# A change to a kernel

A Trainium2 kernel in raw Bass. Each change is traced through the code before it is run; then its result is given, and at the end why.

## The inputs

From the reference program:

~~~python
D_MODEL = 1024
BATCH = 1
SEQ = 512
DEPTH = 1
N_META = 16
BLOCK = 128
LEAD_PAD = BLOCK - N_META
SB_HEAD_DIM = 64
SB_WIDTH = D_MODEL // 2
SB_HEADS = SB_WIDTH // SB_HEAD_DIM
HG_HEAD_DIM = 128
HG_WIDTH = D_MODEL - SB_WIDTH
HG_HEADS = HG_WIDTH // HG_HEAD_DIM
MIX_WIDTH = SB_WIDTH + HG_WIDTH
IN_SPLITS = [SB_WIDTH, SB_WIDTH, SB_WIDTH, HG_WIDTH, HG_WIDTH, HG_WIDTH, HG_WIDTH]
IN_PROJ_WIDTH = sum(IN_SPLITS)
N_GROUPS = 4
EXPERTS_PER_GROUP = 8
N_EXPERTS = N_GROUPS * EXPERTS_PER_GROUP
TOP_K_IN_GROUP = 2
EXPERT_FF = D_MODEL // 2
MOE_BLOCK = 128
EPS = 1e-6
CHUNK = 64
CONV_CH = D_MODEL
CONV_K = 31
D_INNER = 2 * D_MODEL
HEAD_DIM = 64
N_HEADS = D_INNER // HEAD_DIM
N_GROUPS_2 = 8
HEADS_PER_GROUP = N_HEADS // N_GROUPS_2
D_STATE = 128
SSM_CONV_K = 4
XBC_CH = D_INNER + 2 * N_GROUPS_2 * D_STATE
FFN_HIDDEN = ((8 * D_MODEL // 3 + 255) // 256) * 256
RMS_EPS = 1e-6
LN_EPS = 1e-5
OFF_Z = 2 * CONV_CH
OFF_XBC = OFF_Z + D_INNER
OFF_DT = OFF_XBC + XBC_CH
def setup_inputs(seed=0):
    out = dict(first_inputs(seed))
    for name, value in second_inputs(seed + 1).items():
        if name != "x":
            out[name + "_2"] = value
    return out
def setup_inputs(seed=0):
    import zlib
    import numpy as np
    out = dict(_drawn_inputs(seed))
    spreads = {}
    factors = {'b_router_group': 2.891,
     'b_router_expert': 4.405,
     'gate_b_2': 8.0,
     'glu_b_2': 5.987,
     'conv_dw_b_2': 3.212,
     'conv_ln_b_2': 6.348,
     'conv_pw_b_2': 3.91,
     'ssm_conv_b_2': 2.851}
    for name, (base, spread) in spreads.items():
        noise = np.random.default_rng([zlib.crc32(name.encode()), seed]).standard_normal(out[name].shape)
        drawn = base * np.exp(spread * noise) if base else spread * noise
        out[name] = jnp.asarray(drawn.astype(out[name].dtype))
    for name, factor in factors.items():
        out[name] = (out[name] * factor).astype(out[name].dtype)
    return out
~~~

## The kernel

This version passes the check below. Parts that the changes do not touch are left out, as marked.

~~~python
from contextlib import ExitStack
import concourse.bass as bass
from concourse import mybir
ALU = mybir.AluOpType
ACT = mybir.ActivationFunctionType
AX = mybir.AxisListType
F32 = mybir.dt.float32
F32R = mybir.dt.float32r
I32 = mybir.dt.int32
U32 = mybir.dt.uint32
P = 128
T = 512
NEVER = 2.0 ** 30
NT = T // P
D = 1024
KD = D // P
# ... lines 17 to 19 left out
UNIT = 2048
EPS = 1e-6
SB_HEADS, SB_DIM = 8, 64
HG_HEADS, HG_DIM = 4, 128
N_GROUPS, PER_GROUP, N_EXPERTS, FF = 4, 8, 32, 512
SLOTS = 64
OVER = (2 * T - 1) // SLOTS
NB = N_EXPERTS + OVER
CONV_K = 31
SSM_K = 4
# ... lines 30 to 53 left out
    VEC_ROWS.append(sum(n for _, n in _tile))
# ... lines 55 to 58 left out
def stage_a(nc, dram, g, sem, banks):
    h, cols, ident, ones, eps = g["h"], g["cols"], g["ident"], g["ones"], g["eps"]
    x_t = dram["x"][0].rearrange("(i p) d -> p i d", p=P)
    w_in = dram["w_in"][0].rearrange("(k p) c -> p k c", p=P)
    with ExitStack() as keep:
        def sb(name, shape, dt=F32, ctx=None):
            return (ctx or keep).enter_context(nc.sbuf_tensor(name, shape, dt))
# ... lines 66 to 83 left out
        with ExitStack() as tmp:
            hm = hv_nat[:, 0:2, :].rearrange("p i d -> p (i d)")
            gbc = hg_nat[:, 0:2, :].rearrange("p i d -> p (i d)")
            sq = sb("sq_a", [P, D], ctx=tmp)
            xn = [sb(f"xn_a{i}", [P, D], ctx=tmp) for i in range(2)]
            ssq, rt, rs = (sb(n, [P, NT + 1], ctx=tmp) for n in ("ssq_a", "rt_a", "rs_a"))
            aT_hi = sb("aT_hi", [P, KD, T + P], F32R, ctx=tmp)
            aT_lo = sb("aT_lo", [P, KD, T + P], F32R, ctx=tmp)
            raw = [g["mixed"][:, 2 * i:2 * i + 2, :].rearrange("p a d -> p (a d)") for i in range(2)]
# ... lines 93 to 103 left out
            units = []
# ... lines 105 to 158 left out
            def _(act):
# ... lines 160 to 179 left out
                for j, i in enumerate(TILES):
# ... lines 181 to 184 left out
                    nc.scalar.activation(sq[:, :], hm if i == NT else h[:, i, :], ACT.Square,
                                         accum_out=ssq[:, i:i + 1]).then_inc(s["ssq"], 1)
                    act.wait_ge(s["ssq"], j + 1)
                    nc.scalar.activation(rt[:, i:i + 1], ssq[:, i:i + 1], ACT.Sqrt, bias=eps[:, 0:1],
                                         scale=1.0 / D).then_inc(s["rt"], 1)
# ... lines 190 to 195 left out
                nc.scalar.activation(keep_r[:, 4:6, :], ones[:, :].unsqueeze(1).to_broadcast([P, 2, P]), ACT.Copy,
                                     scale=0.0)
                for t, tile in enumerate(VEC_TILES):
                    at = 0
# ... lines 200 to 202 left out
                def make_hi(u):
                    act.wait_ge(s_raw[u % 3], 16 * (u // 3 + 1))
                    if u >= 2:
                        act.wait_ge(s["wused"], u - 1)
                    nc.scalar.copy(whi[u % 2][:, :], raw[u % 3]).then_inc(s["whi"], 1)
# ... lines 208 to 250 left out
            def _(dve):
                nc.vector.memset(hm, 0.0).then_inc(s["hm0"], 1)
                def make_lo(u):
                    dve.wait_ge(s["whi"], u + 1)
                    if u >= 2:
                        dve.wait_ge(s["wused"], u - 1)
                    nc.vector.tensor_tensor(wlo[u % 2][:, :], raw[u % 3], whi[u % 2][:, :].bitcast(F32),
                                            ALU.subtract).then_inc(s["wlo"], 1)
# ... lines 259 to 305 left out
            def _(pe):
                def vectors():
                    pe.wait_ge(s["vec"], 16 * sum(len(t) for t in VEC_TILES))
                    at = 0
# ... lines 310 to 386 left out
        FROM = {2: 0, 3: 256, 1: 384, 0: 768}
# ... lines 388 to 390 left out
        with ExitStack() as tmp:
# ... lines 392 to 420 left out
            def _(pe):
                mm = nc.tensor.matmul
                def scores(n):
# ... lines 424 to 430 left out
                    for c in PIECES[j][0]:
                        at = FROM[c] - lo
# ... lines 433 to 453 left out
                def values(hd):
# ... lines 455 to 460 left out
                    for i in range(NT):
                        for c in range(i + 1):
                            at = FROM[c] + (i - c) * P
# ... lines 464 to 491 left out
            def _(act):
# ... lines 493 to 516 left out
                def forget(e):
                    nc.scalar.activation(hfT[:, e, :], hfT[:, e, :], ACT.Identity, bias=lb[:, e:e + 1],
                                         scale=omlb[:, e:e + 1]).then_inc(s["f"], 1)
# ... lines 520 to 540 left out
                for i in range(NT):
                    act.wait_ge(s["ossq"], i + 1)
                    nc.scalar.activation(ort[:, i, :], ossq[:, i, :], ACT.Sqrt, bias=eps[:, 0:1],
                                         scale=1.0 / SB_DIM).then_inc(s["ort"], 1)
            @block.gpsimd
            def _(pool):
                g["sweep"](pool)
                gp = nc.gpsimd
# ... lines 549 to 653 left out
        with ExitStack() as tmp:
# ... lines 655 to 659 left out
            ssq, rt, rs = (sb(n, [P, NT, HG_HEADS], ctx=tmp) for n in ("ssq_c", "rt_c", "rs_c"))
# ... lines 661 to 717 left out
            def _(dve):
# ... lines 719 to 763 left out
                for c in range(NT):
                    dve.wait_ge(s["rt"], c + 1)
                    V.reciprocal(rs[:, c, :], rt[:, c, :]).then_inc(s["rs"], 1)
                    dve.wait_ge(s["rs"], c + 1)
                    for e in range(HG_HEADS):
                        last = V.scalar_tensor_tensor(mixed[:, c, 512 + e * P:512 + e * P + P],
                                                      pall[:, (6 + c) % 8, e * P:e * P + P], rs[:, c, e:e + 1],
# ... lines 771 to 773 left out
            def _(act):
# ... lines 775 to 779 left out
                for c in range(NT):
                    act.wait_ge(s["os"], c + 1)
                    for e in range(HG_HEADS):
                        n = c * HG_HEADS + e
                        if n >= 1:
                            act.wait_ge(s["sq"], n)
                        nc.scalar.activation(sqo[:, :], pall[:, (6 + c) % 8, e * P:e * P + P], ACT.Square,
                                             accum_out=ssq[:, c, e:e + 1]).then_inc(s["sq"], 1)
                    act.wait_ge(s["sq"], (c + 1) * HG_HEADS)
                    nc.scalar.activation(rt[:, c, :], ssq[:, c, :], ACT.Sqrt, bias=eps[:, 0:1],
                                         scale=1.0 / HG_DIM).then_inc(s["rt"], 1)
            @block.gpsimd
            def _(pool):
                g["sweep"](pool)
# ... lines 794 to 813 stand in the diff
    w_gate = dram["w_expert_gate"][0].rearrange("e (p k) f -> p e (k f)", p=P)
    w_up = dram["w_expert_up"][0].rearrange("e (p k) f -> p e (k f)", p=P)
    w_down = dram["w_expert_down"][0].rearrange("e (k p) f -> p e k f", p=P)
    def unit_source(e, j):
        if j < 4:
            w = w_gate if j < 2 else w_up
            c = UNIT * (j % 2)
            return w[:, bass.ds(e, 1), c:c + UNIT].rearrange("p o f -> p (o f)")
        k = 2 * (j - 4)
        return w_down[:, bass.ds(e, 1), k:k + 2, :].rearrange("p o k f -> p (o k) f")
    def load(sp, j, of, slot=None):
        slot = j if slot is None else slot
        place = raw_e[slot] if j < 4 else raw_e[slot].rearrange("p (k c) -> p k c", k=2)
        sp.dma_start(place, unit_source(of, j)).then_inc(s_raw_e[slot], 16)
# ... lines 828 to 830 left out
    s = {n: sem("d_" + n) for n in (
        "gbc wr rb tr hi lo whi wlo wused out res ssq rt rs xn mtr mev log io lg mx pe gs v td "
        "cst tab pfx tabf rowx xg0").split()}
    s_raw = [sem(f"d_raw{i}") for i in range(3)]
    s_mrow = [sem(f"d_mrow{i}") for i in range(2)]
    E = N_EXPERTS
    with ExitStack() as tmp:
        def sb(name, shape, dt=F32):
# ... lines 839 to 849 stand in the diff
        gpad = sb("gpad", [P, NT, 8])
        gm, tv = sb("gm", [P, NT, 8]), sb("tv", [P, NT, 8])
        gi, ti = sb("gi", [P, NT, 8], U32), sb("ti", [P, NT, 8], U32)
        ngm, gsum, pg = sb("ngm", [P, NT]), sb("gsum", [P, NT]), sb("pg", [P, NT])
        gex = sb("gex", [P, NT, N_GROUPS])
# ... lines 855 to 863 left out
        blocks_i, nov, before = sb("blocks_i", [P, E], I32), sb("nov", [P, E + 1]), sb("before_d", [P, E + 1])
# ... lines 865 to 867 left out
        oexp = sb("oexp", [P, OVER])
# ... lines 869 to 881 left out
        block = tmp.enter_context(nc.Block())
        @block.sync
        def _(sp):
            def w_unit(u):
                n, half = divmod(u, 2)
                sp.dma_start(raw[u % 3].rearrange("p (k c) -> p k c", k=4),
# ... lines 888 to 894 stand in the diff
            sp.dma_start(rb[:, N_GROUPS:NR], dram["b_router_expert"]).then_inc(s["rb"], 16)
            for j in (3, 4):
                load(sp, j, 0)
            sp.wait_ge(s["wlo"], 1)
            w_unit(3)
            for j, free in ((1, 2), (2, 3), (0, 4)):
                sp.wait_ge(s["wlo"], free)
                load(sp, j, 0)
            for i in range(NT):
                sp.wait_ge(s["xn"], i + 1)
                sp.dma_start(m_rows[i * P:i * P + P, :], xn[i]).then_inc(s_mrow[i % 2], 16)
            sp.wait_ge(s["log"], NT)
            load(sp, 5, 0)
            for j in range(2):
                sp.wait_ge(s_e["glo"], j + 1)
                load(sp, j, 1)
# ... lines 911 to 913 left out
        def _(pool):
            g["sweep"](pool)
            gp = nc.gpsimd
            gp.iota(iota[:, :], [[1, SLOTS]], 0, 0, allow_small_or_imprecise_dtypes=True).then_inc(s["io"], 1)
            gp.iota(arow[:, :], [[P, 2 * NT]], 1, 1, allow_small_or_imprecise_dtypes=True).then_inc(s["io"], 1)
            gp.memset(gpad[:, :, :], -3.0e38).then_inc(s["io"], 1)
            gp.memset(nov[:, 0:1], 0.0).then_inc(s["io"], 1)
            gp.iota(steps_at[:, :, :], [[SCALE * SLOTS, OVER], [-SCALE * SLOTS, E]], SCALE * SLOTS * (E - 2), 0,
                    allow_small_or_imprecise_dtypes=True).then_inc(s["io"], 1)
            pool.wait_ge(s["ssq"], NT)
            gp.memset(xg[:, :], 0.0).then_inc(s["xg0"], 1)
# ... lines 925 to 930 left out
        def _(act):
            def make_hi(u):
                act.wait_ge(s_raw[u % 3], 16 * (u // 3 + 1))
                if u >= 2:
                    act.wait_ge(s["wused"], u - 1)
                nc.scalar.copy(whi[u % 2], raw[u % 3]).then_inc(s["whi"], 1)
            def mix_hi(k):
                act.wait_ge(s["tr"], k + 1)
                nc.scalar.activation(mixT_hi[:, k, :], banks[k], ACT.Copy, scale=gain(k)).then_inc(s["hi"], 1)
            def squares(i):
                act.wait_ge(s["res"], NT + i + 1)
                nc.scalar.activation(sq[:, :], h[:, i, :], ACT.Square, accum_out=ssq[:, i:i + 1]).then_inc(s["ssq"], 1)
                act.wait_ge(s["ssq"], i + 1)
                nc.scalar.activation(rt[:, i:i + 1], ssq[:, i:i + 1], ACT.Sqrt, bias=eps[:, 0:1],
                                     scale=1.0 / D).then_inc(s["rt"], 1)
# ... lines 946 to 952 left out
            def expert_hi(j):
                act.wait_ge(s_raw_e[j], 16)
                act.wait_ge(s["wused"], 4)
                nc.scalar.copy(whi_e[j], raw_e[j]).then_inc(s_e["ghi"], 1)
# ... lines 957 to 964 left out
            nc.scalar.activation(oha[:, NT, :], ones[:, 0:E], ACT.Copy, scale=0.0).then_inc(s["cst"], 1)
# ... lines 966 to 978 left out
            for i in range(NT):
                nc.scalar.activation(gex[:, i, :], gpad[:, i, 0:N_GROUPS], ACT.Exp, bias=ngm[:, i:i + 1],
                                     accum_out=gsum[:, i:i + 1]).then_inc(s["gs"], 1)
# ... lines 982 to 984 left out
        def _(dve):
            V = nc.vector
            def make_lo(u):
                dve.wait_ge(s["whi"], u + 1)
                if u >= 2:
                    dve.wait_ge(s["wused"], u - 1)
                V.tensor_tensor(wlo[u % 2], raw[u % 3], whi[u % 2].bitcast(F32), ALU.subtract).then_inc(s["wlo"], 1)
# ... lines 992 to 995 left out
            def residual(o):
# ... lines 997 to 999 left out
                V.tensor_tensor(hh, hh, banks[o], ALU.add).then_inc(s["res"], 1)
            def fanned(t):
                return t.rearrange("p (q k) -> p k q", k=KD)
            def normed(i):
                dve.wait_ge(s["rt"], i + 1)
# ... lines 1005 to 1011 stand in the diff
            for k in range(4):
                mix_lo(k)
            make_lo(0)
            for k in range(4, KD):
                mix_lo(k)
            make_lo(1)
            make_lo(2)
            for o in range(NT):
                residual(o)
            make_lo(3)
            dve.wait_ge(s["gbc"], 16)
            residual(4)
            residual(5)
            normed(0)
            residual(6)
            normed(1)
            residual(7)
            normed(2)
            normed(3)
# ... lines 1031 to 1064 left out
            V.tensor_tensor(oha[:, 0:NT, :], oh[:, 0, :, :], oh[:, 1, :, :], ALU.add).then_inc(s["v"], 1)
# ... lines 1066 to 1092 left out
            V.tensor_tensor(g["row_x"][0:SLOTS, :], txs[:, :], trow[:, :], ALU.add).then_inc(s["rowx"], 1)
# ... lines 1094 to 1100 left out
            step(V.tensor_tensor(g["gate"][0][:, :], trec[:, :], pg[:, :], ALU.mult))
            V.tensor_tensor(g["gate"][1][:, :], g["gate"][0][:, :], te[:, :], ALU.mult)
# ... lines 1103 to 1107 left out
        def _(pe):
            mm = nc.tensor.matmul
            def turn(i):
                pe.wait_ge(s["xn"], i + 1)
# ... lines 1112 to 1128 left out
            for k in range(KD):
                for i in range(NT):
                    last = nc.tensor.transpose(banks[k][:, i * P:i * P + P], mixed[:, i, k * P:k * P + P], ident[:, :])
                last.then_inc(s["tr"], 1)
# ... lines 1133 to 1172 left out
    with ExitStack() as tmp:
        def sb(name, shape, dt=F32):
            return tmp.enter_context(nc.sbuf_tensor(name, shape, dt))
        raw, whi, wlo = raw_e, whi_e, wlo_e
# ... lines 1177 to 1187 left out
        LATE = {(E - 2, 5): (E, 0), (E - 1, 4): (E, 1), (E - 1, 5): (E, 2)}
        def used(e, j):
            e, j = LATE.get((e, j), (e, j))
            return (s["gused"], 4 * e + j + 1) if j < 4 else (s["dused"], 2 * e + j - 3)
# ... lines 1192 to 1194 left out
        def made_lo(e, j):
            e, j = LATE.get((e, j), (e, j))
            return (s["glo"], 4 * e + j + 1) if j < 4 else (s["dlo"], 2 * e + j - 3)
# ... lines 1198 to 1201 left out
        block = tmp.enter_context(nc.Block(no_gpsimd_drain=True))
        @block.sync
        def _(sp):
            for e in range(E):
                for at, j in ((e + 1, 0), (e - 2, 5), (e + 1, 1), (e + 1, 2), (e + 1, 3), (e - 1, 4)):
                    if 1 <= at < E and (at, j) not in ((1, 0), (1, 1)):
                        sp.wait_ge(*made_lo(at - 1, j))
                        load(sp, j, at)
# ... lines 1210 to 1215 stand in the diff
                if 0 <= e < E:
                    sem_hi = made_hi(e, j)[0]
                    e, j = LATE.get((e, j), (e, j))
                    act.wait_ge(s_raw[j], 16 * e + 16)
                    if e >= 1:
                        act.wait_ge(*used(e - 1, j))
                    nc.scalar.copy(whi[j], raw[j]).then_inc(sem_hi, 1)
# ... lines 1223 to 1226 left out
            def gate_out(e):
                if e < E:
                    act.wait_ge(*used(e, 1))
                    if e >= 2:
                        act.wait_ge(s["comb"], e - 1)
                    nc.scalar.copy(gate_sb[e % 2], GATE).then_inc(s["gate"], 1)
            def up_out(e):
                if e < E:
                    act.wait_ge(*used(e, 3))
# ... lines 1236 to 1244 left out
            def h_hi(e):
                if 0 <= e < E:
                    act.wait_ge(s["hid"], e + 1)
                    if e >= 2:
                        act.wait_ge(*used(e - 2, 5))
                    nc.scalar.copy(hT_hi[e % 2][:, :, :], hidT[:, :].rearrange("p (k t) -> p k t", k=4)).then_inc(s["hhi"], 1)
            def y_out(e):
                if 0 <= e < E:
                    act.wait_ge(*used(e, 5))
# ... lines 1254 to 1270 left out
                hi(e - 1, 4)
            hi(E - 2, 5)
            silu(E - 1)
            y_out(E - 3)
            hi(E - 1, 4)
# ... lines 1276 to 1281 stand in the diff
            nc.vector.tensor_tensor(st2[:, :], ident[:, 0:SLOTS], ident[:, SLOTS:2 * SLOTS], ALU.add).then_inc(s["st2"], 1)
            def lo(e, j):
                if 0 <= e < E:
                    dve.wait_ge(*made_hi(e, j))
                    sem_lo = made_lo(e, j)[0]
                    e, j = LATE.get((e, j), (e, j))
                    nc.vector.tensor_tensor(wlo[j], raw[j], whi[j].bitcast(F32), ALU.subtract).then_inc(sem_lo, 1)
# ... lines 1289 to 1313 left out
                h_lo(e - 1)
                lo(e + 1, 3)
                lo(e - 1, 4)
            lo(E - 2, 5)
            hidden(E - 1)
# ... lines 1319 to 1324 stand in the diff
            def scatter(b):
                pool.indirect_dma_start(y_rows, bass.IndirectOffsetOnAxis(row_y[0:SLOTS, b:b + 1], 0), y[b % 2][0:SLOTS, :],
                                        None, bounds_check=2 * T - 1, oob_is_err=False).then_inc(s_ysc[b % 2], 16)
            for e in range(E + 3):
                if e + 1 < E:
# ... lines 1330 to 1337 left out
        def _(pe):
            mm = nc.tensor.matmul
            def x_turn(e):
# ... lines 1341 to 1343 left out
                for k in range(KD):
                    w = P if k == 0 else SLOTS
                    last = nc.tensor.transpose(XT[:, k * SLOTS:k * SLOTS + w], xg[0:w, k * P:k * P + P], ident[0:w, 0:w])
                last.then_inc(s["xt"], 1)
            def project(e, out, j0):
                x = xs[e % 2]
                for j in (j0, j0 + 1):
                    pe.wait_ge(*made_lo(e, j))
# ... lines 1352 to 1357 left out
            def combine(e):
                pe.wait_ge(s["gate"], e + 1)
# ... lines 1360 to 1367 left out
            def down(e):
# ... lines 1369 to 1371 left out
                for j in (4, 5):
                    pe.wait_ge(*made_lo(e, j))
                    for half in range(2):
                        for k in range(2):
                            kk = 2 * (j - 4) + k
                            c = slice(half * 512, half * 512 + 512)
                            at = LATE.get((e, j), (e, j))[1]
                            last = split_mm(nc, Y[half][0:SLOTS, :], hT_hi[e % 2][:, kk, :], hT_lo[e % 2][:, kk, :],
                                            k2(whi[at])[:, k, c], k2(wlo[at])[:, k, c], kk == 0, kk == 3)
                    last.then_inc(used(e, j)[0], 1)
            pe.wait_ge(s["st2"], 1)
            x_turn(0)
            for e in range(E + 2):
                if e < E:
                    pe.wait_ge(s["xlo"], e + 1)
                    if e >= 1:
                        pe.wait_ge(s["gate"], e)
# ... lines 1389 to 1402 left out
    s = {n: sem("o_" + n) for n in "xg0 w xg xt xc gu sg hid ht hc down y ysc".split()}
    g["gathers"] += [s["xg"], s["ysc"]]
    with ExitStack() as tmp:
        def sb(name, shape, dt=F32):
            return tmp.enter_context(nc.sbuf_tensor(name, shape, dt))
# ... lines 1408 to 1413 left out
        block = tmp.enter_context(nc.Block(no_gpsimd_drain=True))
# ... lines 1415 to 1434 left out
        def _(pool):
            g["sweep"](pool)
            n = pool.value_load(over_e[0:1, OVER:OVER + 1], min_val=0, max_val=OVER)
            with pool.If(n > 0):
# ... lines 1439 to 1448 left out
                pool.wait_ge(s["ysc"], 16 * OVER)
# ... lines 1450 to 1508 left out
class Weights:
    SLOTS = 2
    def __init__(self, nc, sem, sb, sources):
        self.nc, self.sources = nc, sources
        self.s_raw = [sem(f"w_raw{i}") for i in range(self.SLOTS)]
        self.s_hi, self.out = sem("w_hi"), sem("w_used")
        self.s_lo = [sem(f"w_lo{i}") for i in range(self.SLOTS)]
        self.raw = [sb(f"w_raw{i}", [P, UNIT]) for i in range(self.SLOTS)]
        self.hi = [sb(f"w_hi{i}", [P, UNIT], F32R) for i in range(self.SLOTS)]
        self.lo = [sb(f"w_lo{i}", [P, UNIT], F32R) for i in range(self.SLOTS)]
    def sems(self):
        return self.s_raw + self.s_lo + [self.s_hi, self.out]
    def load(self, sp, u):
        i = u % self.SLOTS
        if u >= len(self.sources):
            return
        if u >= self.SLOTS:
            sp.wait_ge(*self.made(u - self.SLOTS))
        for place, src in self.sources[u]:
            sp.dma_start(place(self.raw[i][:, :]), src).then_inc(self.s_raw[i], 16)
    def make_hi(self, act, u):
        i = u % self.SLOTS
        if u >= len(self.sources):
            return
        act.wait_ge(self.s_raw[i], 32 * (u // self.SLOTS + 1))
        if u >= self.SLOTS:
            act.wait_ge(self.out, 2 * (u - self.SLOTS + 1))
        self.nc.scalar.copy(self.hi[i][:, :], self.raw[i][:, :]).then_inc(self.s_hi, 1)
    def make_lo(self, eng, u, engine=None):
        i = u % self.SLOTS
        if u >= len(self.sources):
            return
        eng.wait_ge(self.s_hi, u + 1)
        (engine or self.nc.vector).tensor_tensor(self.lo[i][:, :], self.raw[i][:, :], self.hi[i][:, :].bitcast(F32),
                                                 ALU.subtract).then_inc(self.s_lo[i], 1)
    def made(self, u):
        return self.s_lo[u % self.SLOTS], u // self.SLOTS + 1
    def halves(self, u, k):
        return tuple(t[u % self.SLOTS][:, :].rearrange("p (k c) -> p k c", k=k) for t in (self.hi, self.lo))
# ... lines 1548 to 1555 left out
def rms_root(nc, act, s, n, src, sq, ssq, rt, eps):
    nc.scalar.activation(sq, src, ACT.Square, accum_out=ssq).then_inc(s["ssq"], 1)
    act.wait_ge(s["ssq"], n + 1)
    nc.scalar.activation(rt, ssq, ACT.Sqrt, bias=eps[:, 0:1], scale=1.0 / D).then_inc(s["rt"], 1)
def rms_scale(nc, dve, s, n, rt, rs):
    dve.wait_ge(s["rt"], n + 1)
    nc.vector.reciprocal(rs, rt).then_inc(s["rs"], 1)
    dve.wait_ge(s["rs"], n + 1)
def turn_rows(nc, pe, s, i, xn, banks, ident, first=None):
    pe.wait_ge(s["xn"], i + 1)
    for half in range(2):
        if first is None and i >= 1:
            pe.wait_ge(s["lo"], 2 * (i - 1) + half + 1)
        for k in range(4):
            last = nc.tensor.transpose(banks[(6 if first is None else first) + half][:, k * P:k * P + P], xn[:, (4 * half + k) * P:(4 * half + k + 1) * P],
                                       ident[:, :])
        last.then_inc(s["tr"], 1)
def turned_hi(nc, act, s, i, banks, hi, first=6):
    for half in range(2):
        act.wait_ge(s["tr"], 2 * i + half + 1)
        nc.scalar.copy(hi[:, 4 * half:4 * half + 4, i * P:i * P + P],
                       banks[first + half].rearrange("p (k t) -> p k t", k=4)).then_inc(s["hi"], 1)
def turned_lo(nc, dve, s, i, banks, hi, lo, first=6):
    for half in range(2):
        dve.wait_ge(s["hi"], 2 * i + half + 1)
        nc.vector.tensor_tensor(lo[:, 4 * half:4 * half + 4, i * P:i * P + P],
                                banks[first + half].rearrange("p (k t) -> p k t", k=4),
                                hi[:, 4 * half:4 * half + 4, i * P:i * P + P].bitcast(F32), ALU.subtract).then_inc(s["lo"], 1)
def second_block_units(dram):
    w = dram["w_in_2"][0].rearrange("(k p) c -> p k c", p=P)
    w_pw, w_so, w_out, w_gu, w_down = (dram[n][0].rearrange("(k p) c -> p k c", p=P)
                                       for n in ("conv_pw_w_2", "ssm_out_w_2", "w_out_2", "w_gate_up_2", "w_down_2"))
    GW = SSM_RANK * SSM_HD
    units, at = [], {}
    for n in range(SSM_GROUPS):
        for kind in ("x", "bc", "glu", "z") + ("glu",) * (n == 0):
            c = sum(k[0] == "glu" for k in at)
            if kind == "glu" and c >= KD:
                continue
            at[kind, c if kind == "glu" else n] = len(units)
            units.append({"x": columns(w, OFF_XBC + n * GW, OFF_XBC + n * GW + P, P),
                          "bc": columns(w, OFF_B + n * P, OFF_C + n * P, P),
                          "glu": columns(w, c * P, D + c * P, P),
                          "z": columns(w, OFF_Z + n * GW, OFF_Z + n * GW + P, P)}[kind])
    at["ssm_gate"] = len(units)
    units += [columns(w, OFF_GATE + D + 2 * n * P, OFF_GATE + D + (2 * n + 1) * P, P) for n in range(4)]
    at["conv_gate"] = len(units)
    units += [columns(w, OFF_GATE + 2 * n * P, OFF_GATE + (2 * n + 1) * P, P) for n in range(4)]
    at["pw"] = len(units)
    units += [rows(w_pw, 2 * n, 2, 0, D) for n in range(KD // 2)]
    at["ssm_out"] = len(units)
    units += [rows(w_so, 2 * n, 2, 0, D) for n in range(D_INNER // P // 2)]
    at["w_out"] = len(units)
    units += [rows(w_out, 4 * half, 4, 512 * n, 512) for n in range(2) for half in range(2)]
    at["gate_up"] = len(units)
    units += [columns(w_gu, c * P, HIDDEN + c * P, P) for c in range(HIDDEN // P)]
# ... lines 1612 to 1625 stand in the diff
            x0 = ssm.enter_context(nc.sbuf_tensor("xbc0", [P, 4, T], F32))
            A = ssm.enter_context(nc.sbuf_tensor("A", [P, SSM_RANK, T], F32))
# ... lines 1628 to 1709 stand in the diff
        last = split_mm(nc, out, hi[:, k, v * P:v * P + P], lo[:, k, v * P:v * P + P], hT[0][:, k, :], hT[1][:, k, :],
                        k == 0, k == KD - 1)
    last.then_inc(W.out, 1)
def gate_tiles(x0, A):
    return [x0[:, j, :] for j in range(4)] + [A[:, r, :] for r in range(SSM_RANK)]
def groups(nc, dram, g, sem, banks, W, hT, yT, x0, A):
    cols, ident, tri, ones, eps = (g[n] for n in "cols ident tri ones eps".split())
    w = dram["w_in_2"][0].rearrange("(k p) c -> p k c", p=P)
    G, R, H, C = SSM_GROUPS, SSM_RANK, SSM_HEADS, NT
# ... lines 1719 to 1724 left out
    unit_at = g["unit"]
    SG, CG = unit_at["ssm_gate"], unit_at["conv_gate"]
    s = {n: sem("s_" + n) for n in (
        "row dcol dg wdt wdh wdl dtp dt e1 e2 acs acp acT acw fx fb tapx tapb cvx cvb sl zs tx tb cb bn cbm ar alast dtd dte seg "
        "ex A xdt xde stp stc yd yo yr ya yt ssq rt rs yn ty ye vpad sg v tap cd gt".split())}
    def col(name, n):
        return cols[:, VEC_AT[name] + n:VEC_AT[name] + n + 1]
    with ExitStack() as tmp:
        def sb(name, shape, dt=F32):
            return tmp.enter_context(nc.sbuf_tensor(name, shape, dt))
# ... lines 1735 to 1748 left out
        ssq, rt, rs = (sb(n, [P, C]) for n in ("ssq_s", "rt_s", "rs_s"))
# ... lines 1750 to 1775 left out
        def _(sp):
# ... lines 1777 to 1782 left out
            for n in range(G):
# ... lines 1784 to 1789 left out
                sp.dma_start(A[:, :, :].rearrange("p r t -> p (r t)"), acs_rows[n * R:n * R + R, :].rearrange("r t -> (r t)")
                             .partition_broadcast(P)).then_inc(s["ar"], 16)
# ... lines 1792 to 1812 left out
        def _(act):
            act.dma_start(wdt, w[:, :, OFF_DT:OFF_GATE]).then_inc(s["wdt"], 16)
            act.dma_start(dtb[:, :], dram["dt_bias_2"][0].partition_broadcast(P)).then_inc(s["row"], 16)
            act.dma_start(al[:, :], dram["a_log_2"][0].partition_broadcast(P)).then_inc(s["row"], 16)
            act.dma_start(dsk[:, :], dram["d_skip_2"][0].partition_broadcast(P)).then_inc(s["row"], 16)
# ... lines 1818 to 1821 left out
            def first_tap(n, j):
# ... lines 1823 to 1825 left out
                nc.scalar.activation(xb[n % 2][:, j, :], banks[j], ACT.Identity, bias=col("ssm_b", tile),
                                     scale=col("ssm_w", (SSM_K - 1) * 4 * G + tile)).then_inc(done, 1)
# ... lines 1828 to 1831 left out
            def gate(n):
# ... lines 1833 to 1838 left out
            def glu_gate(c):
# ... lines 1840 to 1843 left out
                nc.scalar.activation(v[c % NV][:, DPAD:DPAD + T], banks[1], ACT.Sigmoid, bias=col("glu_b", KD + c)).then_inc(s["sg"], 1)
# ... lines 1845 to 1856 left out
            def normed(n):
                act.wait_ge(s["rs"], n + 1)
                for c in range(C):
                    last = nc.scalar.activation(y[:, c, :], y[:, c, :], ACT.Copy, scale=rs[:, c:c + 1])
                last.then_inc(s["yn"], 1)
# ... lines 1862 to 2098 left out
        def _(pe):
            mm = nc.tensor.matmul
            def unit(kind, n):
# ... lines 2102 to 2232 left out
def mix(nc, dram, g, sem, banks, W, hT, yT, x0, A):
    h, eps, ident, ones = g["h"], g["eps"], g["ident"], g["ones"]
# ... lines 2235 to 2243 left out
    with ExitStack() as tmp:
        def sb(name, shape, dt=F32):
            return tmp.enter_context(nc.sbuf_tensor(name, shape, dt))
# ... lines 2247 to 2253 left out
        xn = [gc[:, 2 * i:2 * i + 2, :].rearrange("p c t -> p (c t)") for i in range(NT)]
        sq = yh[0][:, :, :].rearrange("p c t -> p (c t)")
        ssq, rt, rs = (sb(n, [P, 2 * NT]) for n in ("ssq_m", "rt_m", "rs_m"))
        NORMS = [0, 1, 4, 2, 5, 3, 6, 7]
# ... lines 2258 to 2399 left out
                    V.scalar_tensor_tensor(xn[i], h[:, i, :], rs[:, n:n + 1], gpr[:, :], ALU.mult, ALU.mult).then_inc(s["xn"], 1)
# ... lines 2401 to 2466 left out
def ffn(nc, dram, g, sem, banks, W, hT, out):
    h, eps = g["h"], g["eps"]
# ... lines 2469 to 2473 left out
    s_out = [sem(f"g_stored{i}") for i in range(2)]
    with ExitStack() as tmp:
        def sb(name, shape, dt=F32):
            return tmp.enter_context(nc.sbuf_tensor(name, shape, dt))
# ... lines 2478 to 2481 left out
        ssq = sb("ssq_g", [P, NT, 2])
        sums, rt, rs = (sb(n, [P, NT]) for n in ("sums_g", "rt_g", "rs_g"))
# ... lines 2484 to 2497 left out
        def _(act):
            act.dma_start(gpo, dram["ffn_post_g_2"][0].partition_broadcast(P)).then_inc(s["gpo"], 16)
# ... lines 2500 to 2510 left out
            for i in range(NT):
                act.wait_ge(W.out, 2 * END - 1 if i < 2 else 2 * END)
                for half in range(2):
                    if i or half:
                        act.wait_ge(s["ssq"], 2 * i + half)
                    nc.scalar.activation(hd, banks[2 * i + half], ACT.Square,
                                         accum_out=ssq[:, i, half:half + 1]).then_inc(s["ssq"], 1)
                act.wait_ge(s["sum"], i + 1)
                nc.scalar.activation(rt[:, i:i + 1], sums[:, i:i + 1], ACT.Sqrt, bias=eps[:, 0:1], scale=1.0 / D).then_inc(s["rt"], 1)
        @block.vector
        def _(dve):
# ... lines 2522 to 2530 left out
                V.tensor_tensor(hid[1][:, c, :], hd, hid[0][:, c, :].bitcast(F32), ALU.subtract).then_inc(s["lo"], 1)
# ... lines 2532 to 2534 left out
            for i in range(NT):
                dve.wait_ge(s["ssq"], 2 * i + 2)
                V.tensor_tensor(sums[:, i:i + 1], ssq[:, i, 0:1], ssq[:, i, 1:2], ALU.add).then_inc(s["sum"], 1)
# ... lines 2538 to 2545 left out
                V.tensor_tensor(h[:, i, :], h[:, i, :], fn[i % 2], ALU.add).then_inc(s["x"], 1)
# ... lines 2547 to 2569 left out
    g["clear"](s, W.sems(), s_out)
# ... lines 2571 to 2574 left out
def build(nc, dram, out):
    with ExitStack() as ctx:
        def sb(name, shape, dt=F32):
            return ctx.enter_context(nc.sbuf_tensor(name, shape, dt))
        def sem(name):
            return nc.alloc_semaphore(name)
        stale, swept = [], []
        def clear(named, *lists):
# ... lines 2583 to 2585 left out
            swept.clear()
            stale.extend(x for x in list(named.values()) + [x for group in lists for x in group] if x not in g["gathers"])
        def sweep(pool):
# ... lines 2589 to 2595 left out
            stale.clear()
        pall = ctx.enter_context(nc.psum_tensor("pall", [P, 8, BANK], F32))
        banks = [pall[:, b, :] for b in range(8)]
        g = {"h": sb("h", [P, NT, D]), "cols": sb("cols", [P, VEC_COLS]), "ident": sb("ident", [P, P]),
             "ones": sb("ones", [P, P]), "up": sb("up", [P, P]), "tri": sb("tri", [P, P]),
             "mixed": sb("mixed", [P, NT, D]), "eps": sb("eps", [P, 2]), "pall": pall}
        g["clear"], g["sweep"], g["stale"] = clear, sweep, stale
        g["gathers"] = []
        g["m_rows"] = nc.dram_tensor("m_rows", [T, D], F32, kind="Internal").ap()
        g["y_rows"] = nc.dram_tensor("y_rows", [2 * T, D], F32, kind="Internal").ap()
        g["acs_rows"] = nc.dram_tensor("acs_rows", [SSM_HEADS, T], F32, kind="Internal").ap()
        g["gate"] = [sb(f"gate{k}", [P, NT]) for k in range(2)]
# ... lines 2608 to 2615 stand in the diff
 'conv_pw_w_2', 'conv_pw_b_2', 'ssm_conv_w_2', 'ssm_conv_b_2', 'dt_bias_2', 'a_log_2', 'd_skip_2', 'ssm_norm_g_2',
 'ssm_out_w_2', 'w_out_2', 'mix_post_g_2', 'ffn_pre_g_2', 'w_gate_up_2', 'w_down_2', 'ffn_post_g_2']
_OUTS = [((1, 512, 1024), 'float32')]
def kernel(**inputs):
    import numpy as _np
# ... lines 2621 to 2624 left out
    arrays, dram = {}, {}
    for name in _INS:
        a = _np.ascontiguousarray(inputs[name])
        arrays[f"in_{name}_dram"] = a
        dram[name] = nc.dram_tensor(f"in_{name}_dram", a.shape, _mybir.dt.from_np(a.dtype), kind="ExternalInput").ap()
    shape, dtype = _OUTS[0]
    out = nc.dram_tensor("out_0_dram", shape, _mybir.dt.from_np(_np.dtype(dtype)), kind="ExternalOutput").ap()
# ... lines 2632 to 2634 left out
~~~

## The check

Each version is built for the chip and then run in the instruction-level simulator with its race detector on. The run must end, and the outputs must be finite and agree with the reference within bounds. A version can fail by a data race, a semaphore race, a deadlock, NaN or inf, wrong values, a read of memory that it has not written, or a refusal by the build. The simulator fills memory that was never written with NaN and refuses most reads of bytes that still belong to an earlier tile.

## Change 1, to the kernel above

~~~diff
--- before.py
+++ after.py
@@ -794,20 +794,20 @@
                 nc.gpsimd.memset(acc, 0.0).then_inc(s["cleared"], 1)
         g["clear"](s)
 BIG = 60000.0
-def stage_b(nc, dram, g, sem, banks):
+def stage_b(nc, dram, g, sem, banks, W, hT_all, gains):
     h, cols, ident, ones, eps, mixed = (g[k] for k in "h cols ident ones eps mixed".split())
     w_out = dram["w_out"][0].rearrange("(k p) c -> p k c", p=P)
     m_rows, y_rows = g["m_rows"], g["y_rows"]
     NR = N_GROUPS + N_EXPERTS
     U = 6
     ex = ExitStack()
-    raw_all = ex.enter_context(nc.sbuf_tensor("raw_e", [P, U, UNIT], F32))
-    hi_all = ex.enter_context(nc.sbuf_tensor("whi_e", [P, U, UNIT], F32R))
-    lo_all = ex.enter_context(nc.sbuf_tensor("wlo_e", [P, U, UNIT], F32R))
+    raw_all = ex.enter_context(nc.sbuf_tensor("raw_e", [P, 4, UNIT], F32))
+    lo_all = ex.enter_context(nc.sbuf_tensor("wlo_e", [P, 4, UNIT], F32R))
+    hi_all = hT_all
     xg = ex.enter_context(nc.sbuf_tensor("xg", [P, D], F32))
-    raw_e = [raw_all[:, j, :] for j in range(U)]
-    whi_e = [hi_all[:, j, :] for j in range(U)]
-    wlo_e = [lo_all[:, j, :] for j in range(U)]
+    raw_e = [raw_all[:, j, :] for j in range(4)] + [t[:, :] for t in W.raw]
+    whi_e = [hi_all[:, j, :] for j in range(4)] + [t[:, :] for t in W.hi]
+    wlo_e = [lo_all[:, j, :] for j in range(4)] + [t[:, :] for t in W.lo]
     s_raw_e = [sem(f"e_raw{j}") for j in range(U)]
     s_e = {n: sem("e_" + n) for n in ("ghi glo gused dhi dlo dused st2 xg xt xhi xlo gate up comb sg hid hhi hlo y "
                                       "ysc0 ysc1").split()}
@@ -839,11 +839,11 @@
             return tmp.enter_context(nc.sbuf_tensor(name, shape, dt))
         mixT_hi, mixT_lo = (t[:, 2:4, :].rearrange("p a (k t) -> p (a k) t", t=T) for t in (hi_all, lo_all))
         mT = [raw_e[5][:, D * i:D * i + D].rearrange("p (k t) -> p k t", k=KD) for i in range(2)]
-        steps_at, cmp = (sb(n, [P, OVER, E]) for n in ("steps_at", "cmp"))
+        steps_at, cmp = (gains[:, 1, OVER * E * i:OVER * E * i + OVER * E].rearrange("p (o e) -> p o e", e=E) for i in range(2))
         sq = xg
         xn = [mixed[:, i, :] for i in range(NT)]
         raw, whi, wlo = raw_e[0:3], whi_e[0:2], wlo_e[0:2]
-        gbc = sb("gbc_d", [P, D])
+        gbc = gains[:, 0, :]
         wr, rb = sb("wr", [P, KD, NR]), sb("rb", [1, NR])
         ssq, rt, rs = (sb(n, [P, NT]) for n in ("ssq_d", "rt_d", "rs_d"))
         up_r, ones_r = sb("up_r", [P, P], F32R), sb("ones_r", [P, P], F32R)
@@ -888,7 +888,7 @@
                              w_out[:, 4 * half:4 * half + 4, n * 512:n * 512 + 512]).then_inc(s_raw[u % 3], 16)
             for u in range(3):
                 w_unit(u)
-            sp.dma_start(gbc[:, :], dram["g_ffn"][0].partition_broadcast(P)).then_inc(s["gbc"], 16)
+            sp.dma_start(gbc, dram["g_ffn"][0].partition_broadcast(P)).then_inc(s["gbc"], 16)
             sp.dma_start(wr[:, :, 0:N_GROUPS], dram["w_router_group"][0].rearrange("(p k) c -> p k c", p=P)).then_inc(s["wr"], 16)
             sp.dma_start(wr[:, :, N_GROUPS:NR], dram["w_router_expert"][0].rearrange("(p k) c -> p k c", p=P)).then_inc(s["wr"], 16)
             sp.dma_start(rb[:, 0:N_GROUPS], dram["b_router_group"]).then_inc(s["rb"], 16)
@@ -1005,7 +1005,7 @@
                 V.reciprocal(rs[:, i:i + 1], rt[:, i:i + 1]).then_inc(s["rs"], 1)
                 dve.wait_ge(s["rs"], i + 1)
                 V.scalar_tensor_tensor(xn[i].rearrange("p (k q) -> p k q", k=KD), fanned(h[:, i, :]), rs[:, i:i + 1],
-                                       fanned(gbc[:, :]), ALU.mult, ALU.mult).then_inc(s["xn"], 1)
+                                       fanned(gbc), ALU.mult, ALU.mult).then_inc(s["xn"], 1)
             def expert_lo(j):
                 dve.wait_ge(s_e["ghi"], j + 1)
                 V.tensor_tensor(wlo_e[j], raw_e[j], whi_e[j].bitcast(F32), ALU.subtract).then_inc(s_e["glo"], 1)
@@ -1210,6 +1210,12 @@
             for (at, j), (turn, place) in LATE.items():
                 sp.wait_ge(*made_lo(turn - 1, place))
                 load(sp, j, at, place)
+            sp.dma_start(gains[:, 0, :], dram["g_final"].unsqueeze(0)[0].partition_broadcast(P)).then_inc(g["s_gains"], 16)
+            sp.dma_start(gains[:, 1, :], dram["mix_pre_g_2"][0].partition_broadcast(P)).then_inc(g["s_gains"], 16)
+            sp.wait_ge(*made_lo(E - 2, 4))
+            sp.wait_ge(*made_lo(E - 3, 5))
+            for u in range(2):
+                W.load(sp, u)
         @block.scalar
         def _(act):
             def hi(e, j):
@@ -1276,6 +1282,9 @@
             h_hi(E - 1)
             hi(E - 1, 5)
             y_out(E - 2)
+            act.wait_ge(*used(E - 2, 4))
+            W.make_hi(act, 0)
+            W.make_hi(act, 1)
             y_out(E - 1)
         @block.vector
         def _(dve):
@@ -1319,6 +1328,8 @@
             lo(E - 1, 4)
             h_lo(E - 1)
             lo(E - 1, 5)
+            W.make_lo(dve, 0)
+            W.make_lo(dve, 1)
         @block.gpsimd
         def _(pool):
             g["sweep"](pool)
@@ -1612,14 +1623,8 @@
     at["down"] = len(units)
     units += [rows(w_down, 2 * n, 2, 0, D) for n in range(HIDDEN // P // 2)]
     return units, at
-def stage_c(nc, dram, g, sem, banks, out):
+def stage_c(nc, dram, g, sem, banks, W, hT, out):
     with ExitStack() as keep:
-        def sb(name, shape, dt=F32):
-            return keep.enter_context(nc.sbuf_tensor(name, shape, dt))
-        hT = [sb(n, [P, KD, T], F32R) for n in ("hT2_hi", "hT2_lo")]
-        units, g["unit"] = second_block_units(dram)
-        W = Weights(nc, sem, sb, units)
-        join(nc, dram, g, sem, banks, W, hT)
         g["stale"].extend(g["gathers"])
         with ExitStack() as ssm:
             yT = ssm.enter_context(nc.sbuf_tensor("yT", [P, D_INNER // P, T], F32))
@@ -1628,82 +1633,98 @@
             groups(nc, dram, g, sem, banks, W, hT, yT, x0, A)
             mix(nc, dram, g, sem, banks, W, hT, yT, x0, A)
         ffn(nc, dram, g, sem, banks, W, hT, out)
-def join(nc, dram, g, sem, banks, W, hT):
+def join(nc, dram, g, sem, banks, hT, gains):
     h, eps, ident = g["h"], g["eps"], g["ident"]
-    s = {n: sem("j_" + n) for n in "gf gp sum ssq rt rs x xn tr hi lo".split()}
+    s = {n: sem("j_" + n) for n in "e2 sum hg sq1 sq2 v rt rs r1 xn tr hi lo x".split()}
     s_y = [sem(f"j_y{i}") for i in range(NT)]
     y_rows = g["y_rows"].rearrange("(k i p) d -> p k i d", p=P, k=2)
+    gf, gp = gains[:, 0, :], gains[:, 1, :]
     with ExitStack() as tmp:
         def sb(name, shape, dt=F32):
             return tmp.enter_context(nc.sbuf_tensor(name, shape, dt))
         yk = sb("yk", [P, 2, NT, D])
-        gf, gp, sq = sb("gf", [P, D]), sb("gp", [P, D]), sb("sq_j", [P, D])
-        xn = [sb(f"xn_j{i}", [P, D]) for i in range(NT)]
-        ssq, rt, rs = (sb(n, [P, 2 * NT]) for n in ("ssq_j", "rt_j", "rs_j"))
-        NORMS = [0, 1, 2, 4, 3, 5, 6, 7]
+        sq = sb("sq_j", [P, D])
+        xn = sb("xn_j", [P, NT, D])
+        hg = yk[:, 0, :, :]
+        eps2 = sb("eps2", [P, 1])
+        ssq1, ssq2, v, rt1, rt12, rs1, rs12 = (sb(n, [P, NT]) for n in "ssq1_j ssq2_j v_j rt1_j rt12_j rs1_j rs12_j".split())
         block = tmp.enter_context(nc.Block())
         @block.sync
         def _(sp):
             for i in range(NT):
                 for k in range(2):
                     sp.dma_start(yk[:, k, i, :], y_rows[:, k, i, :]).then_inc(s_y[i], 16)
-            for u in range(2):
-                W.load(sp, u)
         @block.gpsimd
         def _(pool):
+            nc.gpsimd.memset(eps2[:, :], EPS * EPS).then_inc(s["e2"], 1)
             g["sweep"](pool)
         @block.scalar
         def _(act):
-            act.dma_start(gf[:, :], dram["g_final"].unsqueeze(0)[0].partition_broadcast(P)).then_inc(s["gf"], 16)
-            act.dma_start(gp[:, :], dram["mix_pre_g_2"][0].partition_broadcast(P)).then_inc(s["gp"], 16)
-            for at, n in enumerate(NORMS):
-                i = n % NT
-                if n < NT:
-                    act.wait_ge(s["sum"], 2 * i + 2)
-                else:
-                    act.wait_ge(s["x"], i + 1)
-                rms_root(nc, act, s, at, h[:, i, :], sq[:, :], ssq[:, n:n + 1], rt[:, n:n + 1], eps)
+            act.wait_ge(s["e2"], 1)
+            def roots(i):
+                act.wait_ge(s["sum"], 2 * i + 2)
+                nc.scalar.activation(sq[:, :], h[:, i, :], ACT.Square, accum_out=ssq1[:, i:i + 1]).then_inc(s["sq1"], 1)
+                act.wait_ge(s["hg"], i + 1)
+                act.wait_ge(s["sq1"], i + 1)
+                nc.scalar.activation(sq[:, :], hg[:, i, :], ACT.Square, accum_out=ssq2[:, i:i + 1]).then_inc(s["sq2"], 1)
+                act.wait_ge(s["v"], i + 1)
+                nc.scalar.activation(rt12[:, i:i + 1], v[:, i:i + 1], ACT.Sqrt, bias=eps2[:, 0:1], scale=1.0 / D)
+                nc.scalar.activation(rt1[:, i:i + 1], ssq1[:, i:i + 1], ACT.Sqrt, bias=eps[:, 0:1], scale=1.0 / D).then_inc(s["rt"], 1)
+                if i < NT - 1:
+                    act.wait_ge(s["sq2"], i + 1)
+            def rows_out(i):
+                act.wait_ge(s["r1"], i + 1)
+                nc.scalar.activation(h[:, i, :], hg[:, i, :], ACT.Copy, scale=rs1[:, i:i + 1]).then_inc(s["x"], 1)
+            roots(0)
+            for i in range(1, NT):
+                roots(i)
+                turned_hi(nc, act, s, i - 1, banks, hT[0], 2 * i - 2)
+            turned_hi(nc, act, s, NT - 1, banks, hT[0], 2 * NT - 2)
             for i in range(NT):
-                turned_hi(nc, act, s, i, banks, hT[0])
-                if i < 2:
-                    W.make_hi(act, i)
+                rows_out(i)
         @block.vector
         def _(dve):
-            dve.wait_ge(s["gf"], 16)
-            dve.wait_ge(s["gp"], 16)
+            V = nc.vector
+            dve.wait_ge(g["s_gains"], 32)
             def joined(i):
                 dve.wait_ge(s_y[i], 32)
-                for k in range(2):
-                    nc.vector.scalar_tensor_tensor(h[:, i, :], yk[:, k, i, :], g["gate"][k][:, i:i + 1], h[:, i, :], ALU.mult,
-                                                   ALU.add).then_inc(s["sum"], 1)
-                    dve.wait_ge(s["sum"], 2 * i + k + 1)
-            def normed(n):
-                i = n % NT
-                rms_scale(nc, dve, s, NORMS.index(n), rt[:, n:n + 1], rs[:, n:n + 1])
-                if n < NT:
-                    nc.vector.scalar_tensor_tensor(h[:, i, :], h[:, i, :], rs[:, n:n + 1], gf[:, :], ALU.mult,
-                                                   ALU.mult).then_inc(s["x"], 1)
-                else:
-                    dve.wait_ge(s["x"], i + 1)
-                    nc.vector.scalar_tensor_tensor(xn[i][:, :], h[:, i, :], rs[:, n:n + 1], gp[:, :], ALU.mult,
-                                                   ALU.mult).then_inc(s["xn"], 1)
+                V.scalar_tensor_tensor(h[:, i, :], yk[:, 0, i, :], g["gate"][0][:, i:i + 1], h[:, i, :], ALU.mult,
+                                       ALU.add).then_inc(s["sum"], 1)
+                dve.wait_ge(s["sum"], 2 * i + 1)
+                V.scalar_tensor_tensor(h[:, i, :], yk[:, 1, i, :], g["gate"][1][:, i:i + 1], h[:, i, :], ALU.mult,
+                                       ALU.add).then_inc(s["sum"], 1)
+                dve.wait_ge(s["sum"], 2 * i + 2)
+                V.tensor_tensor(hg[:, i, :], h[:, i, :], gf, ALU.mult).then_inc(s["hg"], 1)
+            def both(i):
+                dve.wait_ge(s["sq2"], i + 1)
+                V.scalar_tensor_tensor(v[:, i:i + 1], ssq1[:, i:i + 1], EPS, ssq2[:, i:i + 1], ALU.mult, ALU.add).then_inc(s["v"], 1)
+            def normed(i):
+                dve.wait_ge(s["rt"], i + 1)
+                V.reciprocal(rs12[:, i:i + 1], rt12[:, i:i + 1]).then_inc(s["rs"], 1)
+                V.reciprocal(rs1[:, i:i + 1], rt1[:, i:i + 1]).then_inc(s["r1"], 1)
+                dve.wait_ge(s["rs"], i + 1)
+                V.scalar_tensor_tensor(xn[:, i, :], hg[:, i, :], rs12[:, i:i + 1], gp, ALU.mult, ALU.mult).then_inc(s["xn"], 1)
             joined(0)
             joined(1)
+            both(0)
             normed(0)
             joined(2)
+            both(1)
             normed(1)
+            turned_lo(nc, dve, s, 0, banks, *hT, 0)
             joined(3)
-            for n in NORMS[2:]:
-                normed(n)
-            for i in range(NT):
-                turned_lo(nc, dve, s, i, banks, *hT)
-                if i < 2:
-                    W.make_lo(dve, i)
+            both(2)
+            normed(2)
+            turned_lo(nc, dve, s, 1, banks, *hT, 2)
+            both(3)
+            normed(3)
+            turned_lo(nc, dve, s, 2, banks, *hT, 4)
+            turned_lo(nc, dve, s, 3, banks, *hT, 6)
         @block.tensor
         def _(pe):
             for i in range(NT):
-                turn_rows(nc, pe, s, i, xn[i], banks, ident)
-    g["clear"](s, s_y)
+                turn_rows(nc, pe, s, i, xn[:, i, :], banks, ident, 2 * i)
+    g["clear"](s, s_y, [g["s_gains"]])
 def product(nc, pe, W, u, v, out, hT):
     hi, lo = W.halves(u, KD)
     for k in range(KD):
@@ -2608,8 +2629,15 @@
         g["row_x"], g["row_y"] = sb("row_x", [P, NB], U32), sb("row_y", [P, NB], U32)
         g["over_e"] = sb("over_e", [P, OVER + 1], I32)
         stage_a(nc, dram, g, sem, banks)
-        stage_b(nc, dram, g, sem, banks)
-        stage_c(nc, dram, g, sem, banks, out)
+        units, g["unit"] = second_block_units(dram)
+        W = Weights(nc, sem, sb, units)
+        hT_all = sb("hT2", [P, 4, UNIT], F32R)
+        hT = [hT_all[:, 2 * i:2 * i + 2, :].rearrange("p a (k t) -> p (a k) t", t=T) for i in range(2)]
+        g["s_gains"] = sem("j_gains")
+        with nc.sbuf_tensor("gains", [P, 2, D], F32) as gains:
+            stage_b(nc, dram, g, sem, banks, W, hT_all, gains)
+            join(nc, dram, g, sem, banks, hT, gains)
+        stage_c(nc, dram, g, sem, banks, W, hT, out)
 _INS = ['x', 'meta_tokens', 'lb_logits', 'g_mix', 'w_in', 'sb_gain', 'hg_gain', 'w_out', 'g_ffn', 'w_router_group',
  'b_router_group', 'w_router_expert', 'b_router_expert', 'w_expert_gate', 'w_expert_up', 'w_expert_down', 'g_final',
  'mix_pre_g_2', 'w_in_2', 'gate_b_2', 'glu_b_2', 'conv_dw_w_2', 'conv_dw_b_2', 'conv_ln_g_2', 'conv_ln_b_2',
~~~

### Trace

1. The hunks in diff order.
 - `stage_b` takes `W, hT_all, gains`. `raw_all` and `lo_all` shrink to four units, and `hi_all` becomes `hT_all`. Slots 4 and 5 of raw, hi and lo become `W.raw`, `W.hi` and `W.lo`.
 - `steps_at` and `cmp` move to `gains[:, 1]`. `gbc` becomes `gains[:, 0]`, with two matching uses.
 - The expert block's sync queue loads the two gains (`s_gains`) and `W` units 0 and 1. ACT makes their hi parts and DVE their lo parts.
 - `stage_c` loses `hT`, `W` and `join`.
 - `join` is rewritten with new semaphores, banks 0 to 7, fused norms and an `eps2` tile.
 - `build` allocates `W`, `hT2`, `s_gains` and `gains`.

2. Shapes and views. `OVER = 1023 // 64 = 15` and `E = 32`, so `OVER * E = 480`. The two views span columns 0:480 and 480:960 of 1024, disjoint from each other and from `gains[:, 0, :]`. `mixT_hi` takes `hi_all[:, 2:4, :]` and `mixT_lo` takes `lo_all[:, 2:4, :]`, both within four units. `mT` in `raw_e[5]` is `W.raw[1]`, 2048 columns, which holds two rows of 1024. `hT[i]` merges (a k) with strides 2048 and 512, which is one stride of 512 and count 8, as `[P, KD, T]` needs.

3. Space. In the first block of `stage_b` the units still total 18 x 8 KiB. `gains` adds 8192 bytes, and 4096 + 3840 leave, so growth is 256 bytes. In the expert block growth is 8 KiB, but its tiles and the overflow block's are left out, so no total can be formed. `join` drops the large stage buffers and holds 52 KiB of its own. `stage_c` keeps the same 80 KiB of `hT` and `W` as before.

4. Do the `W` loads overwrite live expert weights? `LATE` moves (30,5), (31,4) and (31,5) to slots 0, 1 and 2. The last user of slot 4 is therefore (30,4), and of slot 5 (29,5). The queue waits `made_lo(E - 2, 4)`, which is dlo >= 2*30+1 = 61, and `made_lo(E - 3, 5)`, dlo >= 60. The lo step reads raw after waiting on hi, which also read raw, so both readers are finished. The queue's loop loads (30,4) and (29,5) at e = 31, before these waits.

5. Are `W.hi` and `W.lo` free? ACT waits `used(E - 2, 4)`, dused >= 61. `down` increments dused in the order (29,5) = 60, then (30,4) = 61, so both slots' matmuls are done. `make_hi` waits `s_raw[i]` >= 32: two DMAs of 16 for each unit, because `columns(...)` takes two column starts for "x" and "bc". DVE's `make_lo` waits `s_hi` >= 1, then 2, and inherits ACT's wait on PE.

6. Can that new ACT wait stall the block? It stands after `hi(E - 1, 5)`, so PE has every hi part. The `W` loads wait for lo(30,4), which DVE runs in its loop at e = 31, and for the `LATE` loads, which need glo of expert 31. None depends on `y_out(E - 1)`. DVE's additions come after `lo(E - 1, 5)`, its last printed work. No cycle is found.

7. The gains DMAs overwrite `gbc`, `steps_at` and `cmp`. Those are first-block data; that block is a plain `nc.Block()` and ends before the expert block begins. `dve.wait_ge(g["s_gains"], 32)` in `join` waits for both full DMAs. The Trainium skill's DMA page says that only the full count means that all data landed; two DMAs of 16 on one semaphore with a wait for 32 satisfies that.

8. Could the overflow block spoil `W`? Units 0 and 1 already live in `W.hi` and `W.lo` when it runs, and its buffers are left out. A use of `raw_e[4]` there would be harmless, since raw is dead after `make_lo`. A use of `whi_e[4]` or `wlo_e[4]` would not be. No printed line shows one; this remains unseen.

9. `join` by hand.
 - DVE runs joined(0), joined(1): sum = 4, hg = 2. `both(0)` needs sq2 >= 1.
 - ACT roots(0) sees sum >= 2, squares h, waits hg >= 1 and sq1 >= 1, squares hg (sq2 = 1), then waits v >= 1, which `both(0)` gives. rt = 1 releases normed(0), xn = 1.
 - ACT roots(1) needs sum 4, hg 2 and v 2; DVE does joined(2), both(1), normed(1), then turned_lo(0), which waits hi 1 and 2. ACT gives those in turned_hi(0) right after roots(1), from PE's tr 1 and 2.
 - Middle trip: roots(2) needs sum 6 and v 3. DVE reaches both(2) after turned_lo(0) and joined(3). turned_lo(1) needs hi 4, given after roots(2).
 - Last trip: roots(3) needs sum 8 and v 4. both(3) follows turned_lo(1), already served. turned_lo(2) and (3) follow turned_hi(2) and (3). No deadlock.

10. Hazards in `join`. `sq` is rewritten only after sq1 or sq2 is awaited. `hg` aliases `yk[:, 0]`: its write waits sum >= 2i+1 and 2i+2, so the first product has finished reading. `rt12` carries no increment, while the following `rt1` activation does. ScalarE is strict FIFO per the tensor-engine page, and passing loops likewise increment on the last of a run. `rows_out(i)` overwrites h after r1; the reader of h on DVE was finished by the hg wait, and ACT's own Square by sq1. `xn` reads hg, ordered through sq2, which ACT reached after hg.

11. PSUM. `turn_rows(..., 2 * i)` has no lo wait, but row tile i writes only banks 2i and 2i+1, up to 7. ACT reads after tr, DVE after hi. No bank is written twice, so the removed waits protected a reuse that no longer exists. The skill's bank collision warning is met by that chain.

12. Arithmetic. rs1 = 1/sqrt(S1/D + eps). The second root is S2*rs1²/D + eps, so rs1*rs2 = 1/sqrt((S2 + eps*S1)/D + eps²). `v = ssq1*EPS + ssq2` and `eps2 = EPS*EPS` match. xn = hg*rs12*gp and h = hg*rs1 match the former result. `eps2` is written before ACT's `e2` wait passes.

13. Semaphores. `x` is incremented and no longer awaited, like the last `lo` increments of the old `join`, which the block end had to cover. `s_gains` joins the clear list only after its wait. `W` ends `join` in the old state: two units loaded and made. `g["stale"].extend(g["gathers"])` still follows `join`.

14. Weighing: no printed line gives a fault. The riskiest access is the `W` load and split into slots 4 and 5 under the running expert pipeline, closed by `made_lo(E - 2, 4)` and `act.wait_ge(*used(E - 2, 4))`. What remains is the space of the expert block and hidden uses of slots 4 and 5 in the overflow block. The forecast is a pass.

Verdict before the run: it passes the check (chance of passing: 78 in 100).

### Result

The version passed the check. It also gave the right result on a Trainium2 chip.

## Why change 1 passed

A near version deadlocked:

~~~text
DeadlockException: Deadlock detected!
simulate(): machine quiescent with 51 timeline(s) still parked — deadlock:
  core 0 I-9248: parked on SemWait { wait: SyncWait { sync_type: semaphore, id: 121, ant_name: Some("j_v"), wait_mode: sem_ge_imm, wait_value: Some(3), wait_reg: None }, receive_overhead_ns: 8 }
  core 0 I-9319: parked on SemWait { wait: SyncWait { sync_type: semaphore, id: 127, ant_name: Some("j_hi"), wait_mode: sem_ge_imm, wait_value: Some(1), wait_reg: None }, receive_overhead_ns: 7 }
[cut]
~~~

From that version to this one:

~~~diff
--- before.py
+++ after.py
@@ -1677,10 +1677,8 @@
                 nc.scalar.activation(h[:, i, :], hg[:, i, :], ACT.Copy, scale=rs1[:, i:i + 1]).then_inc(s["x"], 1)
             roots(0)
-            roots(1)
-            roots(2)
-            turned_hi(nc, act, s, 0, banks, hT[0], 0)
-            roots(3)
             for i in range(1, NT):
-                turned_hi(nc, act, s, i, banks, hT[0], 2 * i)
+                roots(i)
+                turned_hi(nc, act, s, i - 1, banks, hT[0], 2 * i - 2)
+            turned_hi(nc, act, s, NT - 1, banks, hT[0], 2 * NT - 2)
             for i in range(NT):
                 rows_out(i)
~~~

The easiest place to break was the interleaving in `join` between ACT and DVE, which wait on each other in both directions. DVE runs `both(1)`, `normed(1)`, `turned_lo(..., 0, ...)`, `joined(3)`, `both(2)`. The first `turned_lo` waits for `j_hi` >= 1, which only `turned_hi(..., 0, ...)` on ACT increments. `roots(2)` on ACT waits for `s["v"]` >= 3, which only `both(2)` on DVE increments.

In the near version ACT issued `roots(2)` before `turned_hi` of tile 0. ACT parked on `j_v` with wait value 3 and DVE on `j_hi` with wait value 1, each needing an instruction behind the other's wait. The two lines printed from the message name these two waits.

This version's loop issues `roots(i)` and then `turned_hi(nc, act, s, i - 1, banks, hT[0], 2 * i - 2)`, so hi of tile 0 follows `roots(1)`, whose v >= 2 comes from `both(1)`, ahead of DVE's first `turned_lo`. The same holds for tile 1: `roots(2)` needs v 3 from `both(2)`, before `turned_lo` of tile 1. The deciding rule, that each engine's own stream blocks at its wait, follows from the code and the message.

The trace in hindsight. The forecast was right. Step 9 decided it: it runs both engines' orders and finds `turned_hi(0)` right after `roots(1)`. Its last trip is also right: `both(3)` gives v = 4 after `turned_lo` of tile 1, which needs hi 3 and 4, issued after `roots(2)`. Steps 3 and 8 rested on left-out lines: the pass settles the space doubt, and shows that the overflow block did not spoil `W` in the run made. Step 5 judged two DMAs per load from the callers of `columns`, whose body is not printed; `32 * (u // self.SLOTS + 1)` in `make_hi` supports it.

To carry over. When a change interleaves per-tile stages on two engines that wait on each other, write both issue orders side by side and check that every increment awaited stands before, not behind, any wait that needs an instruction behind the waiter's own wait.
